# A change to a kernel

A Trainium2 kernel in Tile. Each change is traced through the code before it is run; then its result is given, and at the end why.

## The inputs

From the reference program:

~~~python
D_MODEL = 1024
BATCH = 1
SEQ = 256
DEPTH = 2
N_MIXERS = 2
ATTN_HEADS = 16
ATTN_HEAD_DIM = D_MODEL // ATTN_HEADS
ROT_DIM = ATTN_HEAD_DIM // 4
ROPE_THETA = 500000.0
MOBA_BLOCK = 256
MOBA_TOPK = 3
Q_CHUNK = 64
MLSTM_HEADS = 8
MLSTM_QK_DIM = D_MODEL // (2 * MLSTM_HEADS)
MLSTM_V_DIM = D_MODEL // MLSTM_HEADS
MLSTM_CHUNK = 64
GATE_SOFTCAP = 15.0
MLSTM_IN_WIDTH = 2 * MLSTM_HEADS * MLSTM_QK_DIM + MLSTM_HEADS * MLSTM_V_DIM + D_MODEL + 2 * MLSTM_HEADS
D_FF = ((8 * D_MODEL + 3 * 256 - 1) // (3 * 256)) * 256
RMS_EPS = 1e-6
kernel_name = "hybrid_moba_mlstm_swiglu"
_drawn_inputs = setup_inputs
def setup_inputs(seed: int = 0) -> dict:
    key = jax.random.key(seed)
    ks = jax.random.split(key, 16)
    n_attn = (DEPTH + 1) // 2
    n_mlstm = DEPTH // 2
    out_scale = (2 * DEPTH) ** -0.5
    def dense(k, shape, fan_in, scale=1.0):
        return jax.random.normal(k, shape, jnp.float32) * (scale * fan_in ** -0.5)
    def gain(k, shape):
        return 1.0 + 0.02 * jax.random.normal(k, shape, jnp.float32)
    x = jax.random.normal(ks[0], (BATCH, SEQ, D_MODEL), jnp.float32)
    attn_norm = gain(ks[1], (n_attn, D_MODEL))
    attn_w_qkv = dense(ks[2], (n_attn, D_MODEL, 3 * D_MODEL), D_MODEL)
    attn_w_o = dense(ks[3], (n_attn, D_MODEL, D_MODEL), D_MODEL, out_scale)
    mlstm_norm = gain(ks[4], (n_mlstm, D_MODEL))
    mlstm_w_in = dense(ks[5], (n_mlstm, D_MODEL, MLSTM_IN_WIDTH), D_MODEL)
    i_bias = 0.1 * jax.random.normal(ks[6], (n_mlstm, MLSTM_HEADS), jnp.float32)
    f_bias = (jnp.linspace(3.0, 6.0, MLSTM_HEADS, dtype=jnp.float32)[None, :]
              + 0.1 * jax.random.normal(ks[7], (n_mlstm, MLSTM_HEADS), jnp.float32))
    mlstm_b_gates = jnp.concatenate([i_bias, f_bias], axis=-1)
    mlstm_head_norm = gain(ks[8], (n_mlstm, D_MODEL))
    mlstm_w_out = dense(ks[9], (n_mlstm, D_MODEL, D_MODEL), D_MODEL, out_scale)
    ffn_norm = gain(ks[10], (DEPTH, D_MODEL))
    ffn_w_gate_up = dense(ks[11], (DEPTH, D_MODEL, 2 * D_FF), D_MODEL)
    ffn_w_down = dense(ks[12], (DEPTH, D_FF, D_MODEL), D_FF, out_scale)
    final_norm = gain(ks[13], (D_MODEL,))
    return {"x": x, "attn_norm": attn_norm, "attn_w_qkv": attn_w_qkv, "attn_w_o": attn_w_o,
            "mlstm_norm": mlstm_norm, "mlstm_w_in": mlstm_w_in, "mlstm_b_gates": mlstm_b_gates,
            "mlstm_head_norm": mlstm_head_norm, "mlstm_w_out": mlstm_w_out,
            "ffn_norm": ffn_norm, "ffn_w_gate_up": ffn_w_gate_up, "ffn_w_down": ffn_w_down,
            "final_norm": final_norm}
def setup_inputs(seed=0):
    import zlib
    import numpy as np
    out = dict(_drawn_inputs(seed))
    spreads = {}
    factors = {'attn_norm': 8.0,
     'mlstm_norm': 4.339,
     'mlstm_head_norm': 8.0,
     'ffn_norm': 4.773,
     'final_norm': 2.739}
    for name, (base, spread) in spreads.items():
        noise = np.random.default_rng([zlib.crc32(name.encode()), seed]).standard_normal(out[name].shape)
        drawn = base * np.exp(spread * noise) if base else spread * noise
        out[name] = __import__('jax').numpy.asarray(drawn.astype(out[name].dtype))
    for name, factor in factors.items():
        out[name] = (out[name] * factor).astype(out[name].dtype)
    return out
~~~

## The kernel

This version passes the check below.

~~~python
from contextlib import ExitStack
from heapq import heappop, heappush
from itertools import islice
import concourse.bass as bass
import concourse.tile as tile
from concourse import mybir
from concourse._compat import with_exitstack
F32 = mybir.dt.float32
F32R = mybir.dt.float32r
BF16 = mybir.dt.bfloat16
AF = mybir.ActivationFunctionType
ALU = mybir.AluOpType
PSUM = bass.MemoryType.PSUM
P = 128
S = 256
NF = 8
NJ = 22
EPS = 1e-6
LOOK = 4
WBUFS = 8
RAW = 4
LAG = 5
WARM = 16
P_POOL = ()
A_D1, A_D2, A_D3, A_D4, A_D5, A_D6, A_R, A_S = 1, 4, 1, 1, 1, 1, 3, 4
MAN = {mybir.EngineType.DVE, mybir.EngineType.Activation}
A_START, A_STEP, A_T, A_V, A_V8 = 26, 3.0, 9, 16, 66
M_START, M_STEP, M_A, M_B, M_C, M_G2, M_G3 = 32, 5.0, 2, 8, 18, 22, 26
C_COS, C_SIN, C_AMASK, C_ID = 0, 256, 512, 768
C_EMASK, C_TRIU, C_TRIS, C_ID2, C_END = 896, 1152, 1280, 1408, 1416
V_ATTN, V_FFN0, V_MLSTM, V_FFN1, V_HEAD, V_BIAS, V_END = 0, 8, 16, 24, 32, 40, 56
def unit_names():
    def each(name, ids):
        return [(name, i, h) for i in ids for h in range(2)]
    def outer(name):
        return [(name + "*", k, 0) for k in range(NF)]
    def ffn(l):
        n = outer(f"gu{l}")
        nd = 0
        for j in range(4, NJ):
            while nd <= j - LAG and j >= 6:
                n.append((f"d{l}", nd // 2, nd % 2))
                nd += 1
            n += each(f"gu{l}", [j])
        return n + [(f"d{l}", i // 2, i % 2) for i in range(nd, NJ)]
    n = outer("aqk") + each("av", (0, 1)) + each("aqk", (4, 5, 6)) + each("av", (2,)) + each("aqk", (7,))
    n += each("av", (3,)) + each("ao", range(4)) + ffn(0)
    n += outer("mqk") + each("mv", (0, 1)) + each("mo", (0, 1)) + each("mv", (2, 3)) + each("mo", (2, 3))
    n += each("mout", range(4)) + ffn(1)
    return n
@with_exitstack
def trunk_kernel(ctx: ExitStack, tc: tile.TileContext, x, w, wg, fw, tab, out):
    nc = tc.nc
    names = unit_names()
    index = {n: i for i, n in enumerate(names)}
    const = ctx.enter_context(tc.tile_pool(name="const", bufs=1))
    raw_pool = ctx.enter_context(tc.tile_pool(name="raw", bufs=RAW))
    w_pool = ctx.enter_context(tc.tile_pool(name="wsplit", bufs=WBUFS))
    xp = ctx.enter_context(tc.tile_pool(name="xp", bufs=1))
    sm = ctx.enter_context(tc.tile_pool(name="small", bufs=2))
    ps_pool = ctx.enter_context(tc.tile_pool(name="ps", bufs=4, space=PSUM))
    acc_pool = ctx.enter_context(tc.tile_pool(name="acc", bufs=4, space=PSUM))
    ctx.enter_context(tc.manual_schedule(engines={mybir.EngineType.PE}))
    def ps_tile():
        return ps_pool.tile([P, 512], F32, name="ps", tag="ps")
    def acc_tile():
        return acc_pool.tile([P, 512], F32, name="acc", tag="acc")
    warm = const.tile([P, S], BF16, name="warm")
    nc.gpsimd.memset(warm, 0.0)
    wps = acc_tile()
    for _ in range(WARM):
        nc.tensor.matmul(wps[:, 0:S], lhsT=warm[:, 0:P], rhs=warm, start=True, stop=True)
    dummy = const.tile([P, 1], F32, name="dummy")
    nc.scalar.activation(dummy, warm[:, 0:1], AF.Exp)
    XV = xp.tile([P, V_END + NF * S], F32, name="XV")
    vt = XV[:, 0:V_END]
    X = XV[:, V_END:].rearrange("p (f t) -> p f t", f=NF)
    tab_t = const.tile([P, C_END], F32, name="tab_t")
    raws = []
    split = {}
    def pieces(c):
        return (slice(0, S), slice(S, 1024)) if c == 0 else (slice(0, 1024),)
    def load(upto):
        while len(raws) < min(upto, len(names)):
            c = len(raws)
            raw = raw_pool.tile([P, 1024], F32, name="raw", tag="raw")
            if c < NF:
                o = V_END + c * S
                o = slice(o if c else 0, o + S)
                nc.sync.dma_start(out=XV[:, o], in_=x[:, o])
            for sl in pieces(c):
                nc.sync.dma_start(out=raw[:, sl], in_=w[c][:, sl])
            if c == 5:
                nc.sync.dma_start(out=tab_t, in_=tab)
            raws.append(raw)
    def prefetch(upto):
        for c in range(len(split), min(upto, len(names))):
            load(c + RAW - 1)
            wh = w_pool.tile([P, 1024], F32R, name="wh", tag="wh")
            wl = w_pool.tile([P, 1024], F32R, name="wl", tag="wl")
            cuts = (0, S, 512, 1024) if c == 0 else (0, 512, 1024) if c == 1 else (0, 1024)
            for sl in map(slice, cuts, cuts[1:]):
                nc.scalar.copy(wh[:, sl], raws[c][:, sl])
                nc.vector.tensor_sub(wl[:, sl], raws[c][:, sl], wh[:, sl].bitcast(F32))
                if c < NF and sl.start == 0:
                    n0.feed(c)
            split[c] = (wh, wl)
    def unit(name, i, h, look=LOOK):
        c = index[(name, i, h)]
        prefetch(c + 1 + look)
        return split[c]
    tcos = tab_t[:, C_COS:C_COS + S]
    tsin = tab_t[:, C_SIN:C_SIN + S]
    amask = tab_t[:, C_AMASK:C_AMASK + S]
    ident = tab_t[:, C_ID:C_ID + P]
    meancol = const.tile([P, 1], F32, name="meancol")
    nc.gpsimd.memset(meancol, 1.0 / 1024.0)
    mhalf = const.tile([P, 2], F32, name="mhalf")
    nc.gpsimd.memset(mhalf, -0.5)
    def mm(o, lhsT, rhs, start, stop):
        nc.tensor.matmul(o, lhsT=lhsT, rhs=rhs, start=start, stop=stop, skip_group_check=True)
    def mm3(o, a, b, start, stop):
        mm(o, a[0], b[0], start, False)
        mm(o, a[0], b[1], False, False)
        mm(o, a[1], b[0], False, stop)
    class Norm:
        def __init__(self, col):
            self.col = col
            self.h = xp.tile([P, NF, S], F32R, name="xh", tag="xh")
            self.l = xp.tile([P, NF, S], F32R, name="xl", tag="xl")
            self.ssum = None
            self.order = ExitStack()
        def feed(self, f):
            wc = vt[:, self.col + f:self.col + f + 1]
            nc.scalar.activation(self.h[:, f], X[:, f], AF.Copy, scale=wc)
            nc.vector.scalar_tensor_tensor(out=self.l[:, f], in0=X[:, f], scalar=wc,
                                           in1=self.h[:, f].bitcast(F32), op0=ALU.mult, op1=ALU.subtract)
        def square(self, f):
            if self.ssum is None:
                self.ssum = sm.tile([P, S], F32, name="ssum", tag="ssum", bufs=1)
                nc.gpsimd.tensor_mul(self.ssum, X[:, f], X[:, f])
            else:
                sq = sm.tile([P, S], F32, name="sq", tag="sq")
                nc.gpsimd.tensor_mul(sq, X[:, f], X[:, f])
                nc.gpsimd.tensor_add(self.ssum, self.ssum, sq)
        def mean(self):
            ms = acc_tile()
            for t in range(2):
                mm(ms[:, t:t + 1], self.ssum[:, t * P:(t + 1) * P], meancol, True, True)
            self.r = sm.tile([P, 2], F32, name="r", tag="r")
            nc.vector.tensor_scalar(self.r, ms[:, 0:2], EPS, None, op0=ALU.add)
            nc.gpsimd.tensor_tensor(out=self.r, in0=self.r, in1=mhalf, op=ALU.pow)
        def rows(self):
            pb = acc_tile()
            for t in range(2):
                nc.tensor.transpose(pb[:, t * P:(t + 1) * P], self.r[:, t:t + 1].to_broadcast([P, P]), ident)
            self.R = sm.tile([P, S], F32, name="R", tag="R")
            nc.scalar.copy(self.R, pb[:, 0:S])
        def R2(self):
            return self.R.unsqueeze(1).to_broadcast([P, 2, S])
        def x(self, f):
            return (self.h[:, f], self.l[:, f])
        def xt(self, f, t):
            return (self.h[:, f, t * P:(t + 1) * P], self.l[:, f, t * P:(t + 1) * P])
    def pair_block(name, i, n, bank):
        for k in range(NF):
            if k % 4 == 0:
                u = unit(name, i, k // 4)
            for g in range(2):
                o = (k % 4) * S + g * P
                mm3(bank[:, g * S:(g + 1) * S], (u[0][:, o:o + P], u[1][:, o:o + P]), n.x(k),
                    k == 0 and g == 0, k == NF - 1)
            yield
    def first_block(name, n):
        banks = [ps_tile() for _ in range(4)]
        for k in range(NF):
            u = unit(name + "*", k, 0)
            for i in range(4):
                for g in range(2):
                    o = i * S + g * P
                    mm3(banks[i][:, g * S:(g + 1) * S], (u[0][:, o:o + P], u[1][:, o:o + P]), n.x(k),
                        k == 0 and g == 0, k == NF - 1)
            if k == 0:
                n.order.close()
            if k == (5 if n is n0 else 4):
                n.mean()
            if k == 6:
                n.rows()
        return banks
    def tok_block(name, i0, n, evict, later):
        banks = [acc_tile() for _ in range(2)]
        for k in range(NF):
            if k % 2 == 0:
                u = unit(name, i0 + k // 4, k // 2 % 2)
            for t in range(2):
                wh, wl = (a[:, (k % 2) * 512:(k % 2 + 1) * 512] for a in u)
                mm3(banks[t], n.xt(k, t), (wh, wl), k == 0, k == NF - 1)
                yield
        later(evict, i0 // 2, banks)
    class Stream:
        def __init__(self, *gens):
            self.gens = list(gens)
            self.pos = 0
            self.queue = []
            self.count = 0
        def at(self, pos, f, *args):
            heappush(self.queue, (pos, self.count, f, args))
            self.count += 1
        def later(self, d, f, *args):
            self.at(self.pos + d, f, *args)
        def step(self):
            while self.gens:
                ready, gen = self.gens[0]
                if not ready():
                    return False
                self.gens[0] = (always, gen)
                if next(gen, self) is not self:
                    self.pos += 1
                    return True
                self.gens.pop(0)
            return False
        def run(self):
            while self.queue:
                if self.pos < self.queue[0][0] and self.step():
                    continue
                pos, _, f, args = heappop(self.queue)
                self.pos = max(self.pos, pos)
                f(*args)
            while self.step():
                pass
    def always():
        return True
    def out_tiles(acc, u, rhs, first, last, fs=range(NF)):
        for f in fs:
            o = f * P
            mm3(acc[f // 2][:, (f % 2) * S:(f % 2 + 1) * S], (u[0][:, o:o + P], u[1][:, o:o + P]), rhs,
                first and f % 2 == 0, last)
    def out_steps(acc, name, i, src):
        for b in range(4):
            if i == 0:
                acc.append(acc_tile())
            if b == 0:
                u, rhs = unit(name, i // 2, i % 2), src.pop(i)
            out_tiles(acc, u, rhs, i == 0, False, fs=(2 * b, 2 * b + 1))
            yield
    def residual(acc, b):
        xs = X[:, 2 * b:2 * b + 2].rearrange("p f t -> p (f t)")
        nc.vector.tensor_add(xs, xs, acc[b])
    def finish(acc, steps, col):
        n = Norm(col)
        n.order.enter_context(tc.manual_schedule(engines={mybir.EngineType.DVE, mybir.EngineType.Activation}))
        for b in range(4):
            for i, (u, rhs) in enumerate(steps):
                out_tiles(acc, u, rhs, False, i == len(steps) - 1, fs=(2 * b, 2 * b + 1))
            residual(acc, b)
            if b > 0:
                n.feed(2 * b - 2)
                n.feed(2 * b - 1)
        n.feed(6)
        n.feed(7)
        for f in range(NF):
            n.square(f)
        return n
    def tok_tiles(acc, u, h, t, c, last):
        sl, cs = slice(t * P, (t + 1) * P), slice(c * 512, (c + 1) * 512)
        mm3(acc[2 * t + c], (h[0][:, sl], h[1][:, sl]), (u[0][:, cs], u[1][:, cs]), False, last)
    def finish_last(acc, steps, fwb, fp):
        for t in range(2):
            ss = sm.tile([P, 4], F32, name="ss", tag="fss")
            y = fp.tile([P, 1024], F32, name="yout", tag="yout")
            for c in range(2):
                cs = slice(c * 512, (c + 1) * 512)
                for i, (u, h) in enumerate(steps):
                    tok_tiles(acc, u, h, t, c, i == len(steps) - 1)
                sq = fp.tile([P, 512], F32, name="fsq", tag="fsq")
                nc.scalar.activation(sq, acc[2 * t + c], AF.Square, scale=1.0 / 32.0, accum_out=ss[:, c:c + 1])
                if c == 0:
                    nc.vector.tensor_mul(y[:, cs], acc[2 * t], fwb[:, cs])
            nc.vector.scalar_tensor_tensor(out=ss[:, 2:3], in0=ss[:, 0:1], scalar=EPS, in1=ss[:, 1:2],
                                           op0=ALU.add, op1=ALU.add)
            nc.gpsimd.tensor_tensor(out=ss[:, 3:4], in0=ss[:, 2:3], in1=mhalf[:, 0:1], op=ALU.pow)
            for c in range(2):
                cs = slice(c * 512, (c + 1) * 512)
                if c == 0:
                    nc.scalar.activation(y[:, cs], y[:, cs], AF.Copy, scale=ss[:, 3:4])
                else:
                    nc.vector.scalar_tensor_tensor(out=y[:, cs], in0=acc[2 * t + 1], scalar=ss[:, 3:4],
                                                   in1=fwb[:, cs], op0=ALU.mult, op1=ALU.mult)
                nc.sync.dma_start(out=out[t * P:(t + 1) * P, cs], in_=y[:, cs])
    n = n0 = Norm(V_ATTN)
    prefetch(NF - 1)
    for f in range(NF):
        n.square(f)
    banks = first_block("aqk", n)
    gw = const.tile([P, NF, 16], F32, name="gw")
    nc.sync.dma_start(out=gw, in_=wg)
    gws = const.tile([P, NF, 32], F32R, name="gws")
    nc.scalar.copy(gws[:, :, 0:16], gw)
    nc.vector.tensor_sub(gws[:, :, 16:32], gw, gws[:, :, 0:16].bitcast(F32))
    emask = const.tile([P, S], BF16, name="emask")
    nc.gpsimd.tensor_copy(emask, tab_t[:, C_EMASK:C_EMASK + S])
    idb = const.tile([P, P], BF16, name="idb")
    nc.gpsimd.tensor_copy(idb, ident)
    triu = tab_t[:, C_TRIU:C_TRIU + P]
    tris = tab_t[:, C_TRIS:C_TRIS + P]
    sel = const.tile([P, 8], F32R, name="sel")
    nc.gpsimd.tensor_copy(sel, tab_t[:, C_ID2:C_ID2 + 8])
    AR = const.tile([P, 384], F32R, name="AR")
    nc.gpsimd.memset(AR.bitcast(F32), 0.0)
    def stacks(pool, mv, bufs, ubufs=2):
        u = pool.tile([P, 1024], F32R, name="u", tag="u", bufs=ubufs)
        nc.scalar.copy(u[:, 0:512], mv)
        nc.vector.tensor_sub(u[:, 512:1024], mv, u[:, 0:512].bitcast(F32))
        st = pool.tile([P, 2, 768], F32R, name="stk", tag="stk", bufs=bufs)
        for hh in range(2):
            r = slice(hh * 64, hh * 64 + 64)
            nc.sync.dma_start(out=st[0:64, hh].bitcast(F32), in_=u[r, 0:768].bitcast(F32))
            nc.sync.dma_start(out=st[64:128, hh, 0:512].bitcast(F32), in_=u[r, 512:1024].bitcast(F32))
            nc.sync.dma_start(out=st[64:128, hh, 512:768].bitcast(F32), in_=u[r, 0:256].bitcast(F32))
        return st
    def dots(o, T, a0, na, m0, nm):
        a = T[:, 256 + a0:256 + a0 + na]
        mm(o, a, T[:, m0:m0 + nm], True, False)
        mm(o, a, T[:, 512 + m0:512 + m0 + nm], False, True)
    with ExitStack() as actx:
        ap = actx.enter_context(tc.tile_pool(name="attn", bufs=3))
        ap1 = actx.enter_context(tc.tile_pool(name="attn1", bufs=1))
        Cr = ap1.tile([P, S], F32, name="Cr")
        Sr = ap1.tile([P, S], F32, name="Sr")
        nc.gpsimd.tensor_mul(Cr, tcos, n.R)
        nc.gpsimd.tensor_mul(Sr, tsin, n.R)
        VT = ap1.tile([P, 2, 16, P], F32R, name="VT")
        swap = [8 + i if i < 8 else i - 8 if i < 16 else i for i in range(32)]
        st = {}
        def rotary(hp, bank):
            b3 = bank.rearrange("p (g t) -> p g t", g=2)
            qk = ap.tile([P, 512], F32, name="qk", tag="qk", bufs=2)
            sh = ap.tile([P, 512], F32, name="sh", tag="sh", bufs=2)
            qk3, sh3 = (a.rearrange("p (g t) -> p g t", g=2) for a in (qk, sh))
            nc.vector.stream_shuffle(sh, bank, swap)
            nc.vector.tensor_mul(qk3, b3, Cr.unsqueeze(1).to_broadcast([P, 2, S]))
            nc.gpsimd.tensor_mul(sh3, sh3, Sr.unsqueeze(1).to_broadcast([P, 2, S]))
            nc.gpsimd.tensor_add(qk, qk, sh)
            def stack():
                st[hp] = stacks(ap, qk, 3)
            main.later(A_S, stack)
        def v_evict(n0, banks):
            for t in range(2):
                dst = VT[:, t, n0 * 8:n0 * 8 + 8].rearrange("p (h two) d -> p h (two d)", two=2)
                hi = dst.rearrange("p h (c d) -> p h c d", d=64)[:, :, 0::3]
                src = banks[t].rearrange("p (h two d) -> p h two d", two=2, d=64)
                nc.scalar.activation(hi, src, AF.Copy, scale=n.r[:, t:t + 1])
                for o in range(2):
                    nc.vector.scalar_tensor_tensor(out=dst[:, :, 64 + o * 64:128 + o * 64], in0=src[:, :, o],
                                                   scalar=n.r[:, t:t + 1], in1=hi[:, :, o].bitcast(F32),
                                                   op0=ALU.mult, op1=ALU.subtract)
        pr = {}
        def scores(h):
            T = st[h // 2][:, h % 2]
            sc = ps_tile()
            dots(sc[:, 0:P], T, 0, P, 0, P)
            dots(sc[:, P:384], T, P, P, 0, S)
            main.later(A_D1, softmax, h, sc)
        def softmax(h, sc):
            mx = sm.tile([P, 2], F32, name="mx", tag="mx", bufs=3)
            ss = sm.tile([P, 2], F32, name="ss", tag="ss", bufs=3)
            pt = ap.tile([P, 384], F32, name="p", tag="p", bufs=5)
            for t, sl, ms in ((1, slice(P, 384), slice(0, S)), (0, slice(0, P), slice(P, S))):
                nc.vector.tensor_tensor_reduce(out=pt[:, sl], in0=sc[:, sl], in1=amask[:, ms], scale=-0.125,
                                               scalar=3.0e38, op0=ALU.add, op1=ALU.min, accum_out=mx[:, t:t + 1])
                nc.scalar.activation(pt[:, sl], pt[:, sl], AF.Exp, bias=mx[:, t:t + 1], scale=-1.0,
                                     accum_out=ss[:, t:t + 1])
            main.later(A_D2, normalize, h, pt, ss)
        def normalize(h, pt, ss):
            nc.vector.reciprocal(ss, ss)
            for t, sl in ((0, slice(0, P)), (1, slice(P, 384))):
                if t in P_POOL:
                    nc.gpsimd.tensor_scalar(pt[:, sl], pt[:, sl], ss[:, t:t + 1], None, op0=ALU.mult)
                else:
                    nc.scalar.activation(pt[:, sl], pt[:, sl], AF.Copy, scale=ss[:, t:t + 1])
            pr[h] = pt
        pT = {}
        def transposes(h):
            pt = pr.pop(h)
            tp = ps_tile()
            for i in range(3):
                nc.tensor.transpose(tp[:, i * P:(i + 1) * P], pt[:, i * P:(i + 1) * P], ident)
            main.later(A_D3, halves, h, tp)
        def halves(h, tp):
            ph = ap.tile([P, 384], F32R, name="ph", tag="ph", bufs=3)
            pl = ap.tile([P, 384], F32R, name="pl", tag="pl", bufs=3)
            nc.scalar.copy(ph, tp[:, 0:384])
            nc.vector.tensor_sub(pl, tp[:, 0:384], ph.bitcast(F32))
            pT[h] = (ph, pl)
        ot = {}
        pair = {}
        def values(h):
            hp, hh = h // 2, h % 2
            if hh == 0:
                pair[hp] = ps_tile()
            po = pair[hp]
            c = hh * S
            a = pT.pop(h)
            mm(po[:, c:c + S], VT[:, 0, h], a[0][:, 0:S], True, False)
            mm(po[:, c:c + S], VT[:, 0, h], a[1][:, 0:S], False, False)
            mm(po[:, c + P:c + S], VT[:, 1, h], a[0][:, S:384], False, False)
            mm(po[:, c + P:c + S], VT[:, 1, h], a[1][:, S:384], False, True)
            if hh == 0:
                return
            main.later(A_D4, heads_out, hp, po)
        def heads_out(hp, po):
            o = ap.tile([P, S], F32, name="o", tag="o", bufs=2)
            for hh in range(2):
                r, q = slice(hh * 64, hh * 64 + 64), slice(64 - hh * 64, 128 - hh * 64)
                nc.scalar.copy(o[r, :], po[q, hh * S:(hh + 1) * S])
                nc.vector.tensor_add(o[r, :], po[r, hh * S:(hh + 1) * S], o[r, :])
            oh = ap.tile([P, S], F32R, name="oh", tag="oh", bufs=4)
            ol = ap.tile([P, S], F32R, name="ol", tag="ol", bufs=4)
            nc.scalar.copy(oh, o)
            nc.vector.tensor_sub(ol, o, oh.bitcast(F32))
            ot[hp] = (oh, ol)
        def qk(hp):
            b = ps_tile()
            yield from pair_block("aqk", hp, n, b)
            main.later(A_D5, rotary, hp, b)
        acc = []
        v1 = tok_block("av", 2, n, v_evict, lambda *a: main.later(A_D6, *a))
        main = Stream((always, tok_block("av", 0, n, v_evict, lambda *a: main.later(A_D6, *a))), *[(always, qk(hp)) for hp in (4, 5, 6)],
                      (always, islice(v1, 8)), (always, qk(7)), (always, v1),
                      *[((lambda hp=hp: hp in ot), out_steps(acc, "ao", hp, ot)) for hp in range(7)])
        for hp in range(4):
            main.at(A_R * hp, rotary, hp, banks[hp])
        for h in range(16):
            s0 = A_START + A_STEP * h
            main.at(s0, scores, h)
            main.at(s0 + A_T, transposes, h)
            main.at(max(s0 + A_V, A_V8 if h >= 8 else 0), values, h)
        with tc.manual_schedule(engines=MAN):
            main.run()
        n = finish(acc, [(unit("ao", 3, 1), ot.pop(7))], V_FFN0)
    def ffn(l, n, fp, col):
        hid = {}
        last_phase = col is None
        if last_phase:
            fwb = fp.tile([P, 1024], F32, name="fwb", bufs=1)
            nc.sync.dma_start(out=fwb, in_=fw)
        def post(j, bank):
            t = fp.tile([P, 512], F32, name="tgu", tag="tgu", bufs=2)
            nc.vector.tensor_mul(t.rearrange("p (g t) -> p g t", g=2), bank.rearrange("p (g t) -> p g t", g=2),
                                 n.R2())
            s = fp.tile([P, S], F32, name="sil", tag="sil", bufs=2)
            nc.scalar.activation(s, t[:, 0:S], AF.Silu)
            hd = fp.tile([P, S], F32, name="hd", tag="hd", bufs=2)
            nc.vector.tensor_mul(hd, s, t[:, S:512])
            hh = fp.tile([P, S], F32R, name="hh", tag="hh", bufs=7)
            hl = fp.tile([P, S], F32R, name="hl", tag="hl", bufs=7)
            nc.scalar.copy(hh, hd)
            nc.vector.tensor_sub(hl, hd, hh.bitcast(F32))
            hid[j] = (hh, hl)
        banks = first_block(f"gu{l}", n)
        for j in range(4):
            post(j, banks[j])
        acc = []
        def down(j):
            u = unit(f"d{l}", j // 2, j % 2)
            if not acc:
                acc.extend(acc_tile() for _ in range(4))
                if last_phase:
                    for b in range(4):
                        t, c = b // 2, b % 2
                        for i in range(4):
                            nc.tensor.matmul(acc[b][:, i * P:(i + 1) * P], lhsT=X[:, 4 * c + i, t * P:(t + 1) * P],
                                             rhs=ident, start=i == 0, stop=False, is_transpose=True,
                                             skip_group_check=True)
            if last_phase:
                for b in range(4):
                    tok_tiles(acc, u, hid[j], b // 2, b % 2, False)
                hid.pop(j)
            else:
                out_tiles(acc, u, hid.pop(j), j == 0, False)
        nd = 0
        for j in range(4, NJ):
            while nd <= j - LAG and j >= 6:
                down(nd)
                nd += 1
            b = ps_tile() if j > 4 else acc_tile()
            for _ in pair_block(f"gu{l}", j, n, b):
                pass
            post(j, b)
        last = (NJ - 2, NJ - 1) if last_phase else (NJ - 1,)
        while nd < last[0]:
            down(nd)
            nd += 1
        steps = [(unit(f"d{l}", j // 2, j % 2), hid.pop(j)) for j in last]
        if last_phase:
            return finish_last(acc, steps, fwb, fp)
        return finish(acc, steps, col)
    with tc.tile_pool(name="ffn0", bufs=2) as fp:
        n = ffn(0, n, fp, V_MLSTM)
    with ExitStack() as mctx:
        mp = mctx.enter_context(tc.tile_pool(name="ml", bufs=2))
        m1 = mctx.enter_context(tc.tile_pool(name="ml1", bufs=1))
        VV = m1.tile([P, 2, 8, 258], F32R, name="VV")
        nc.gpsimd.memset(VV[:, :, :, 128:129].bitcast(F32), 1.0)
        nc.gpsimd.memset(VV[:, :, :, 257:258].bitcast(F32), 0.0)
        og = m1.tile([P, 2, 1024], F32, name="og")
        nc.scalar.activation(dummy, dummy, AF.Exp)
        banks = first_block("mqk", n)
        mst = {}
        for hp in range(4):
            qkt = m1.tile([P, 512], F32, name=f"mqk{hp}")
            nc.vector.tensor_mul(qkt.rearrange("p (g t) -> p g t", g=2),
                                 banks[hp].rearrange("p (g t) -> p g t", g=2), n.R2())
            mst[hp] = qkt
        gp = acc_tile()
        for k in range(NF):
            for i in range(2):
                mm(gp[0:32, 0:S], gws[:, k], n.x(k)[i], k == 0 and i == 0, k == NF - 1 and i == 1)
        graw = m1.tile([32, S], F32, name="graw", tag="rows")
        nc.scalar.copy(graw, gp[0:32, 0:S])
        def v_evict2(i, banks):
            for t in range(2):
                src = banks[t].rearrange("p (h d) -> p h d", d=P)
                vh = VV[:, t, 4 * i:4 * i + 4, 0:P]
                vl = VV[:, t, 4 * i:4 * i + 4, 129:257]
                nc.scalar.activation(vh, src, AF.Copy, scale=n.r[:, t:t + 1])
                nc.vector.scalar_tensor_tensor(out=vl, in0=src, scalar=n.r[:, t:t + 1], in1=vh.bitcast(F32),
                                               op0=ALU.mult, op1=ALU.subtract)
        G = m1.tile([P, 2, 16], F32, name="G")
        logf = m1.tile([P, 2, 8], F32, name="logf")
        bias = m1.tile([P, 3, 8], F32, name="bias")
        em = m1.tile([P, 2, 8], F32, name="em")
        def gates_1():
            tp = ps_tile()
            for t in range(2):
                nc.tensor.transpose(tp[:, t * 32:(t + 1) * 32], graw[:, t * P:(t + 1) * P], ident[0:32, 0:32])
            for t in range(2):
                g = tp[:, t * 32:(t + 1) * 32]
                nc.vector.scalar_tensor_tensor(out=G[:, t], in0=g[:, 0:16], scalar=n.r[:, t:t + 1],
                                               in1=vt[:, V_BIAS:V_BIAS + 16], op0=ALU.mult, op1=ALU.add)
                nc.vector.scalar_tensor_tensor(out=G[:, t], in0=g[:, 16:32], scalar=n.r[:, t:t + 1],
                                               in1=G[:, t], op0=ALU.mult, op1=ALU.add)
            nc.scalar.activation(G, G, AF.Tanh, scale=1.0 / 15.0)
            nc.vector.tensor_scalar(G, G, 15.0, None, op0=ALU.mult)
            gf = G[:, :, 8:16]
            e = m1.tile([P, 2, 8], F32, name="ge")
            nc.vector.scalar_tensor_tensor(out=e, in0=gf, scalar=-1.0, in1=gf, op0=ALU.mult, op1=ALU.max)
            nc.scalar.activation(e, e, AF.Exp, scale=-1.0)
            d = m1.tile([P, 2, 8], F32, name="gd")
            z = m1.tile([P, 2, 8], F32, name="gz")
            nc.vector.tensor_scalar(d, e, 2.0, None, op0=ALU.add)
            nc.vector.reciprocal(d, d)
            nc.vector.tensor_mul(z, e, d)
            z2 = m1.tile([P, 2, 8], F32, name="gz2")
            nc.vector.tensor_mul(z2, z, z)
            p = m1.tile([P, 2, 8], F32, name="gpoly")
            nc.gpsimd.tensor_scalar(p, z2, 2.0 / 15.0, 2.0 / 13.0, op0=ALU.mult, op1=ALU.add)
            for c in (11, 9, 7, 5, 3, 1):
                nc.gpsimd.tensor_mul(p, p, z2)
                nc.gpsimd.tensor_scalar(p, p, 2.0 / c, None, op0=ALU.add)
            nc.gpsimd.tensor_mul(p, p, z)
            nc.vector.scalar_tensor_tensor(out=logf, in0=gf, scalar=0.0, in1=p, op0=ALU.min, op1=ALU.subtract)
        zrow = m1.tile([8, S], F32, name="zrow")
        nc.gpsimd.memset(zrow, 0.0)
        mrow = m1.tile([8, S], F32, name="mrow")
        frow = m1.tile([8, S], F32, name="frow")
        def gates_2():
            fp = ps_tile()
            mm(fp[:, 0:16], triu, logf.rearrange("p a b -> p (a b)"), True, True)
            mm(fp[:, 16:24], tris, logf[:, 0], True, True)
            nc.vector.tensor_sub(bias[:, 0:2], G[:, :, 0:8], fp[:, 0:16].rearrange("p (a b) -> p a b", a=2))
            nc.vector.tensor_add(bias[:, 2], G[:, 0, 0:8], fp[:, 16:24])
            rp = ps_tile()
            for t in range(2):
                nc.tensor.transpose(rp[0:8, t * P:(t + 1) * P], logf[:, t], ident)
                nc.tensor.transpose(rp[0:8, S + t * P:S + (t + 1) * P], G[:, t, 0:8], ident)
            rows = m1.tile([8, 512], F32, name="rows", tag="rows")
            nc.scalar.copy(rows, rp[0:8, :])
            nc.vector.tensor_tensor_scan(mrow, rows[:, 0:S], rows[:, S:512], 0.0, ALU.add, ALU.max)
            for t in range(2):
                sl = slice(t * P, (t + 1) * P)
                nc.vector.tensor_tensor_scan(frow[:, sl], rows[:, sl], zrow[:, sl], 0.0, ALU.add, ALU.add)
            nc.vector.tensor_sub(frow, frow, mrow)
            nc.scalar.copy(AR[0:8, P:384], frow)
            nc.scalar.copy(AR[0:8, 0:P], frow[:, P:S])
            nc.vector.tensor_sub(AR[32:40, P:384], frow, AR[0:8, P:384].bitcast(F32))
            nc.vector.tensor_sub(AR[32:40, 0:P], frow[:, P:S], AR[0:8, 0:P].bitcast(F32))
        def gates_3():
            mp_ = ps_tile()
            for t in range(2):
                nc.tensor.transpose(mp_[:, t * 8:(t + 1) * 8], mrow[:, t * P:(t + 1) * P], ident[0:8, 0:8])
            nc.scalar.activation(em.rearrange("p a b -> p (a b)"), mp_[:, 0:16], AF.Exp, scale=-2.0)
        pmat = {}
        def heads_e(h):
            ep = ps_tile()
            mm(ep[:, 0:384], sel[:, h:h + 1].to_broadcast([P, P]), AR, True, False)
            mm(ep[:, 0:S], idb, emask, False, True)
            E = mp.tile([P, 384], F32, name="E", tag="E", bufs=2)
            for i, b in enumerate((1, 0, 2)):
                nc.scalar.activation(E[:, i * P:(i + 1) * P], ep[:, i * P:(i + 1) * P], AF.Exp,
                                     bias=bias[:, b, h:h + 1])
            pmat[h] = E
        def heads_a(h):
            E = pmat[h]
            T = mst[h // 2][:, h % 2]
            sp = ps_tile()
            dots(sp[:, P:384], T, 0, P, 0, S)
            dots(sp[:, 0:P], T, P, P, P, P)
            nc.vector.scalar_tensor_tensor(out=E, in0=sp[:, 0:384], scalar=0.125, in1=E, op0=ALU.mult, op1=ALU.mult)
            ph = mp.tile([P, 384], F32R, name="mph", tag="mph", bufs=3)
            pl = mp.tile([P, 384], F32R, name="mpl", tag="mpl", bufs=3)
            nc.scalar.copy(ph, E)
            nc.vector.tensor_sub(pl, E, ph.bitcast(F32))
            pmat[h] = (ph, pl)
        ym = {}
        hpre = {}
        def heads_b(h, t):
            if t == 0:
                hpre[h] = (mp.tile([P, 2, 129], F32, name="hpre", tag="hpre", bufs=2),
                           sm.tile([P, 8], F32, name="hsc", tag="hsc", bufs=3))
            ph, pl = pmat[h]
            hp_, sc = hpre[h]
            sq = mp.tile([P, P], F32, name="hsq", tag="hsq", bufs=1)
            ssq, d2, rs = sc[:, 0:2], sc[:, 2:4], sc[:, 4:6]
            blocks = ((P, 0),) if t == 0 else ((S, 0), (0, 1))
            nb = ps_tile()
            for i, (o, s) in enumerate(blocks):
                mm(nb[:, 0:258], ph[:, o:o + P], VV[:, s, h], i == 0, False)
                mm(nb[:, 0:258], pl[:, o:o + P], VV[:, s, h], False, i == len(blocks) - 1)
            nc.scalar.copy(hp_[:, t], nb[:, 128:257])
            nc.vector.tensor_add(hp_[:, t, 1:129], nb[:, 0:P], hp_[:, t, 1:129])
            nc.scalar.activation(sq, hp_[:, t, 1:129], AF.Square, scale=128.0 ** -0.5, accum_out=ssq[:, t:t + 1])
            if t == 0:
                return
            nc.vector.tensor_mul(d2, hp_[:, :, 0], hp_[:, :, 0])
            nc.vector.tensor_tensor(out=d2, in0=d2, in1=em[:, :, h], op=ALU.max)
            nc.vector.scalar_tensor_tensor(out=rs, in0=d2, scalar=EPS, in1=ssq, op0=ALU.mult, op1=ALU.add)
            nc.gpsimd.tensor_tensor(out=rs, in0=rs, in1=mhalf, op=ALU.pow)
            y = mp.tile([P, 2, P], F32, name="y", tag="y", bufs=3)
            for t in range(2):
                nc.vector.scalar_tensor_tensor(out=y[:, t], in0=hp_[:, t, 1:129], scalar=rs[:, t:t + 1],
                                               in1=og[:, t, h * P:(h + 1) * P], op0=ALU.mult, op1=ALU.mult)
            ym[h] = y
        yt = {}
        def heads_c(h):
            y = ym.pop(h)
            tp = ps_tile()
            for t in range(2):
                nc.tensor.transpose(tp[:, t * P:(t + 1) * P], y[:, t], ident)
            yh = mp.tile([P, S], F32R, name="yh", tag="yh", bufs=5)
            yl = mp.tile([P, S], F32R, name="yl", tag="yl", bufs=5)
            hn = vt[:, V_HEAD + h:V_HEAD + h + 1]
            nc.scalar.activation(yh, tp[:, 0:S], AF.Copy, scale=hn)
            nc.vector.scalar_tensor_tensor(out=yl, in0=tp[:, 0:S], scalar=hn, in1=yh.bitcast(F32), op0=ALU.mult,
                                           op1=ALU.subtract)
            yt[h] = (yh, yl)
        def o_evict(i, banks):
            rh = sm.tile([P, 2], F32, name="rh", tag="rh")
            nc.vector.tensor_scalar(rh, n.r, 0.5, None, op0=ALU.mult)
            for t in range(2):
                o = og[:, t, i * 512:(i + 1) * 512]
                nc.scalar.activation(o, banks[t], AF.Tanh, scale=rh[:, t:t + 1])
                nc.vector.tensor_scalar(o, o, 0.5, 0.5, op0=ALU.mult, op1=ALU.add)
        acc = []
        main = Stream((always, tok_block("mv", 0, n, v_evict2, lambda *a: main.later(0, *a))), (always, tok_block("mo", 0, n, o_evict, lambda *a: main.later(0, *a))),
                      (always, tok_block("mv", 2, n, v_evict2, lambda *a: main.later(0, *a))), (always, tok_block("mo", 2, n, o_evict, lambda *a: main.later(0, *a))),
                      *[((lambda h=h: h in yt), out_steps(acc, "mout", h, yt)) for h in range(7)])
        def m_stacks(hp):
            mst[hp] = stacks(mp, mst[hp], 2, 1)
        main.at(2, gates_1)
        main.at(M_G2, gates_2)
        main.at(M_G3, gates_3)
        for hp in range(4):
            main.at(M_START + M_STEP * 2 * hp - 10, m_stacks, hp)
        for h in range(8):
            s0 = M_START + M_STEP * h
            main.at(s0, heads_e, h)
            main.at(s0 + M_A, heads_a, h)
            s1 = max(s0 + M_B, 65 if h >= 4 else 0)
            main.at(s1, heads_b, h, 0)
            main.at(s1 + 2, heads_b, h, 1)
            main.at(max(s0 + M_C, s1 + 6), heads_c, h)
        main.run()
        n = finish(acc, [(unit("mout", 3, 1), yt.pop(7))], V_FFN1)
    with tc.tile_pool(name="ffn1", bufs=2) as fp:
        ffn(1, n, fp, None)
def _tables():
    import numpy as np
    t = np.zeros((P, C_END), np.float32)
    pos = np.arange(S, dtype=np.float32)
    inv = np.float32(500000.0) ** (-np.arange(0, 16, 2, dtype=np.float32) / np.float32(16))
    ang = pos[:, None] * inv.astype(np.float32)[None, :]
    cos, sin = np.cos(ang).T, np.sin(ang).T
    t[:, C_COS:C_COS + S] = 1.0
    for h in (0, 64):
        t[h:h + 8, C_COS:C_COS + S] = cos
        t[h + 8:h + 16, C_COS:C_COS + S] = cos
        t[h:h + 8, C_SIN:C_SIN + S] = -sin
        t[h + 8:h + 16, C_SIN:C_SIN + S] = sin
    i, j = np.arange(P)[:, None], np.arange(P)[None, :]
    t[:, C_AMASK + P:C_AMASK + S] = np.where(j <= i, 0.0, -1e30)
    t[:, C_ID:C_ID + P] = np.eye(P)
    t[:, C_EMASK:C_EMASK + S] = np.tile(np.where(i <= j, 0.0, -30000.0), (1, 2))
    t[:, C_TRIU:C_TRIU + P] = i <= j
    t[:, C_TRIS:C_TRIS + P] = i > j
    for h in range(8):
        t[h, C_ID2 + h] = 1.0
        t[32 + h, C_ID2 + h] = 1.0
    return t
def _chunks(d):
    import numpy as np
    def cols(a, c0, c1):
        return a[:, c0:c1].reshape(8, P, c1 - c0).transpose(1, 0, 2)
    def pair(a, ca, cb, h):
        u = np.stack([cols(a, ca, ca + P), cols(a, cb, cb + P)], axis=2)
        return u[:, 4 * h:4 * h + 4].reshape(P, 1024)
    def wide(a, c0, i, h):
        k = (i % 2) * 4 + h * 2
        return cols(a, c0 + (i // 2) * 512, c0 + (i // 2) * 512 + 512)[:, k:k + 2].reshape(P, 1024)
    def rows(a, i, h):
        return a[(2 * i + h) * P:(2 * i + h + 1) * P]
    wq, wo = d["attn_w_qkv"][0], d["attn_w_o"][0]
    wi, wu = d["mlstm_w_in"][0], d["mlstm_w_out"][0]
    out = []
    pairs = {"aqk": (wq, 1024, 0), "mqk": (wi, 0, 512)}
    for l in range(2):
        pairs[f"gu{l}"] = (d["ffn_w_gate_up"][l], 0, 2816)
    for n, i, h in unit_names():
        if n.endswith("*"):
            a, ca, cb = pairs[n[:-1]]
            c = np.stack([a[i * P:(i + 1) * P, c0:c0 + 512].reshape(P, 4, P) for c0 in (ca, cb)], axis=2)
            c = c.reshape(P, 1024)
        elif n in pairs:
            a, ca, cb = pairs[n]
            c = pair(a, ca + i * P, cb + i * P, h)
        elif n == "av":
            c = wide(wq, 2048, i, h)
        elif n == "ao":
            c = rows(wo, i, h)
        elif n == "mv":
            c = wide(wi, 1024, i, h)
        elif n == "mo":
            c = wide(wi, 2048, i, h)
        elif n == "mout":
            c = rows(wu, i, h)
        else:
            c = rows(d["ffn_w_down"][int(n[1])], i, h)
        out.append(c)
    return np.stack(out)
def kernel(**inputs):
    import numpy as np
    import concourse.bacc as bacc
    from concourse.bass_utils import run_bass_kernel_spmd
    d = {k: np.asarray(v) for k, v in inputs.items()}
    def col(v):
        return v.reshape(8, P).T
    vec = np.concatenate(
        [col(d["attn_norm"][0]), col(d["ffn_norm"][0]), col(d["mlstm_norm"][0]), col(d["ffn_norm"][1]),
         col(d["mlstm_head_norm"][0]),
         np.broadcast_to(d["mlstm_b_gates"][0][None, :], (P, 16))], axis=1)
    arrays = {
        "x": np.concatenate([vec, d["x"][0].T.reshape(NF, P, S).transpose(1, 0, 2).reshape(P, NF * S)], axis=1),
        "w": _chunks(d),
        "wg": d["mlstm_w_in"][0][:, 3072:3088].reshape(NF, P, 16).transpose(1, 0, 2),
        "fw": np.broadcast_to(d["final_norm"][None, :], (P, 1024)),
        "tab": _tables(),
    }
    arrays = {k: np.ascontiguousarray(v) for k, v in arrays.items()}
    nc = bacc.Bacc("TRN2", target_bir_lowering=False, num_devices=1)
    args = [nc.dram_tensor(k, v.shape, mybir.dt.from_np(v.dtype), kind="ExternalInput").ap()
            for k, v in arrays.items()]
    args.append(nc.dram_tensor("out", (S, 1024), F32, kind="ExternalOutput").ap())
    with tile.TileContext(nc, schedule_with_timeline_sim=True) as tc:
        trunk_kernel(tc, *args)
    r = run_bass_kernel_spmd(nc, [arrays], core_ids=[0])
    return np.asarray(r.results[0]["out"]).reshape(1, S, 1024)
~~~

## The check

Each version is built for the chip and then run in the instruction-level simulator with its race detector on. The run must end, and the outputs must be finite and agree with the reference within bounds. A version can fail by a data race, a semaphore race, a deadlock, NaN or inf, wrong values, a read of memory that it has not written, or a refusal by the build. The simulator fills memory that was never written with NaN and refuses most reads of bytes that still belong to an earlier tile. Tile gives a tile its slot at its first write; tiles of one tag take their slots in the order in which the code first writes them, while other ready work may be reordered; a deadlock over slots is found when the kernel is built.

## Change 1, to the kernel above

~~~diff
--- before.py
+++ after.py
@@ -22,7 +22,8 @@
 LAG = 5
 WARM = 16
 P_POOL = ()
-A_D1, A_D2, A_D3, A_D4, A_D5, A_D6, A_R, A_S = 1, 4, 1, 1, 1, 1, 3, 4
+A_D1, A_X, A_D2, A_N, A_D3, A_L, A_D4, A_O1, A_O2 = 1, 1, 2, 1, 1, 1, 1, 1, 1
+A_O3, A_D5, A_D6, A_E, A_R, A_S, A_S2, A_W = 1, 1, 1, 1, 3, 3, 1, 1
 MAN = {mybir.EngineType.DVE, mybir.EngineType.Activation}
 A_START, A_STEP, A_T, A_V, A_V8 = 26, 3.0, 9, 16, 66
 M_START, M_STEP, M_A, M_B, M_C, M_G2, M_G3 = 32, 5.0, 2, 8, 18, 22, 26
@@ -93,21 +94,30 @@
             if c == 5:
                 nc.sync.dma_start(out=tab_t, in_=tab)
             raws.append(raw)
-    def prefetch(upto):
+    lows = []
+    def low(c, sl):
+        wh, wl = split[c]
+        nc.vector.tensor_sub(wl[:, sl], raws[c][:, sl], wh[:, sl].bitcast(F32))
+    def prefetch(upto, lag=0):
         for c in range(len(split), min(upto, len(names))):
             load(c + RAW - 1)
             wh = w_pool.tile([P, 1024], F32R, name="wh", tag="wh")
             wl = w_pool.tile([P, 1024], F32R, name="wl", tag="wl")
+            split[c] = (wh, wl)
             cuts = (0, S, 512, 1024) if c == 0 else (0, 512, 1024) if c == 1 else (0, 1024)
             for sl in map(slice, cuts, cuts[1:]):
                 nc.scalar.copy(wh[:, sl], raws[c][:, sl])
-                nc.vector.tensor_sub(wl[:, sl], raws[c][:, sl], wh[:, sl].bitcast(F32))
+                lows.append((c, sl))
+                if len(lows) > lag:
+                    low(*lows.pop(0))
                 if c < NF and sl.start == 0:
                     n0.feed(c)
-            split[c] = (wh, wl)
+        while len(lows) > lag:
+            low(*lows.pop(0))
+    wlag = [0]
     def unit(name, i, h, look=LOOK):
         c = index[(name, i, h)]
-        prefetch(c + 1 + look)
+        prefetch(c + 1 + look, wlag[0])
         return split[c]
     tcos = tab_t[:, C_COS:C_COS + S]
     tsin = tab_t[:, C_SIN:C_SIN + S]
@@ -307,16 +317,21 @@
     nc.gpsimd.tensor_copy(sel, tab_t[:, C_ID2:C_ID2 + 8])
     AR = const.tile([P, 384], F32R, name="AR")
     nc.gpsimd.memset(AR.bitcast(F32), 0.0)
-    def stacks(pool, mv, bufs, ubufs=2):
+    def stacks(pool, mv, bufs, ubufs=2, later=None):
         u = pool.tile([P, 1024], F32R, name="u", tag="u", bufs=ubufs)
         nc.scalar.copy(u[:, 0:512], mv)
-        nc.vector.tensor_sub(u[:, 512:1024], mv, u[:, 0:512].bitcast(F32))
         st = pool.tile([P, 2, 768], F32R, name="stk", tag="stk", bufs=bufs)
-        for hh in range(2):
-            r = slice(hh * 64, hh * 64 + 64)
-            nc.sync.dma_start(out=st[0:64, hh].bitcast(F32), in_=u[r, 0:768].bitcast(F32))
-            nc.sync.dma_start(out=st[64:128, hh, 0:512].bitcast(F32), in_=u[r, 512:1024].bitcast(F32))
-            nc.sync.dma_start(out=st[64:128, hh, 512:768].bitcast(F32), in_=u[r, 0:256].bitcast(F32))
+        def rest():
+            nc.vector.tensor_sub(u[:, 512:1024], mv, u[:, 0:512].bitcast(F32))
+            for hh in range(2):
+                r = slice(hh * 64, hh * 64 + 64)
+                nc.sync.dma_start(out=st[0:64, hh].bitcast(F32), in_=u[r, 0:768].bitcast(F32))
+                nc.sync.dma_start(out=st[64:128, hh, 0:512].bitcast(F32), in_=u[r, 512:1024].bitcast(F32))
+                nc.sync.dma_start(out=st[64:128, hh, 512:768].bitcast(F32), in_=u[r, 0:256].bitcast(F32))
+        if later is None:
+            rest()
+        else:
+            later(rest)
         return st
     def dots(o, T, a0, na, m0, nm):
         a = T[:, 256 + a0:256 + a0 + na]
@@ -342,18 +357,22 @@
             nc.gpsimd.tensor_mul(sh3, sh3, Sr.unsqueeze(1).to_broadcast([P, 2, S]))
             nc.gpsimd.tensor_add(qk, qk, sh)
             def stack():
-                st[hp] = stacks(ap, qk, 3)
+                st[hp] = stacks(ap, qk, 3, later=lambda f: main.later(A_S2, f))
             main.later(A_S, stack)
-        def v_evict(n0, banks):
+        def v_evict(n0, banks, part=0):
             for t in range(2):
                 dst = VT[:, t, n0 * 8:n0 * 8 + 8].rearrange("p (h two) d -> p h (two d)", two=2)
                 hi = dst.rearrange("p h (c d) -> p h c d", d=64)[:, :, 0::3]
                 src = banks[t].rearrange("p (h two d) -> p h two d", two=2, d=64)
-                nc.scalar.activation(hi, src, AF.Copy, scale=n.r[:, t:t + 1])
+                if part == 0:
+                    nc.scalar.activation(hi, src, AF.Copy, scale=n.r[:, t:t + 1])
+                    continue
                 for o in range(2):
                     nc.vector.scalar_tensor_tensor(out=dst[:, :, 64 + o * 64:128 + o * 64], in0=src[:, :, o],
                                                    scalar=n.r[:, t:t + 1], in1=hi[:, :, o].bitcast(F32),
                                                    op0=ALU.mult, op1=ALU.subtract)
+            if part == 0:
+                main.later(A_E, v_evict, n0, banks, 1)
         pr = {}
         def scores(h):
             T = st[h // 2][:, h % 2]
@@ -368,11 +387,16 @@
             for t, sl, ms in ((1, slice(P, 384), slice(0, S)), (0, slice(0, P), slice(P, S))):
                 nc.vector.tensor_tensor_reduce(out=pt[:, sl], in0=sc[:, sl], in1=amask[:, ms], scale=-0.125,
                                                scalar=3.0e38, op0=ALU.add, op1=ALU.min, accum_out=mx[:, t:t + 1])
+            main.later(A_X, exps, h, pt, mx, ss)
+        def exps(h, pt, mx, ss):
+            for t, sl in ((1, slice(P, 384)), (0, slice(0, P))):
                 nc.scalar.activation(pt[:, sl], pt[:, sl], AF.Exp, bias=mx[:, t:t + 1], scale=-1.0,
                                      accum_out=ss[:, t:t + 1])
-            main.later(A_D2, normalize, h, pt, ss)
+            main.later(A_D2, recip, h, pt, ss)
+        def recip(h, pt, ss):
+            nc.vector.reciprocal(ss, ss)
+            main.later(A_N, normalize, h, pt, ss)
         def normalize(h, pt, ss):
-            nc.vector.reciprocal(ss, ss)
             for t, sl in ((0, slice(0, P)), (1, slice(P, 384))):
                 if t in P_POOL:
                     nc.gpsimd.tensor_scalar(pt[:, sl], pt[:, sl], ss[:, t:t + 1], None, op0=ALU.mult)
@@ -390,8 +414,11 @@
             ph = ap.tile([P, 384], F32R, name="ph", tag="ph", bufs=3)
             pl = ap.tile([P, 384], F32R, name="pl", tag="pl", bufs=3)
             nc.scalar.copy(ph, tp[:, 0:384])
+            pT[h] = (ph, pl)
+            main.later(A_L, lows_p, h, tp)
+        def lows_p(h, tp):
+            ph, pl = pT[h]
             nc.vector.tensor_sub(pl, tp[:, 0:384], ph.bitcast(F32))
-            pT[h] = (ph, pl)
         ot = {}
         pair = {}
         def values(h):
@@ -413,10 +440,18 @@
             for hh in range(2):
                 r, q = slice(hh * 64, hh * 64 + 64), slice(64 - hh * 64, 128 - hh * 64)
                 nc.scalar.copy(o[r, :], po[q, hh * S:(hh + 1) * S])
+            main.later(A_O1, out_sum, hp, po, o)
+        def out_sum(hp, po, o):
+            for hh in range(2):
+                r = slice(hh * 64, hh * 64 + 64)
                 nc.vector.tensor_add(o[r, :], po[r, hh * S:(hh + 1) * S], o[r, :])
+            main.later(A_O2, out_split, hp, o)
+        def out_split(hp, o):
             oh = ap.tile([P, S], F32R, name="oh", tag="oh", bufs=4)
             ol = ap.tile([P, S], F32R, name="ol", tag="ol", bufs=4)
             nc.scalar.copy(oh, o)
+            main.later(A_O3, out_low, hp, o, oh, ol)
+        def out_low(hp, o, oh, ol):
             nc.vector.tensor_sub(ol, o, oh.bitcast(F32))
             ot[hp] = (oh, ol)
         def qk(hp):
@@ -436,7 +471,10 @@
             main.at(s0 + A_T, transposes, h)
             main.at(max(s0 + A_V, A_V8 if h >= 8 else 0), values, h)
         with tc.manual_schedule(engines=MAN):
+            wlag[0] = A_W
             main.run()
+            wlag[0] = 0
+            prefetch(len(split))
         n = finish(acc, [(unit("ao", 3, 1), ot.pop(7))], V_FFN0)
     def ffn(l, n, fp, col):
         hid = {}
~~~

### Trace

1. Hunks in diff order.
 - Constants: stage distances; `A_D2` 4→2, `A_S` 4→3, new `A_E`, `A_L`, `A_W` and others at 1.
 - `prefetch`/`low`: the `wl` subtraction may trail the `wh` copy by `lag`; tags `raw`, `wh`, `wl`.
 - `stacks`: the `u` low half and six DMAs move into `rest()`; tags `u`, `stk`, and `qk` as its source.
 - `rotary`: passes `later` with `A_S2`.
 - `v_evict`: split into part 0 (ACT, high halves of `VT`) and part 1 (DVE, low halves).
 - `softmax`/`exps`/`recip`/`normalize`: one chain cut in four; `p`, `mx`, `ss`.
 - `halves`/`lows_p`: `ph` first, `pl` one position later; holds a `ps` bank longer.
 - `heads_out`/`out_sum`/`out_split`/`out_low`: `o`, `oh`, `ol`, and the `pair` bank.
 - The run: `wlag[0] = A_W`, then 0 and a flush.

2. Weight lag: can a matmul be written before its `wl`? With lag 1, handling chunk c appends c and emits `low(c-1)`. `unit` for chunk u calls `prefetch(u+5, 1)`, so the chunk pending is u+4 at least, while the caller uses u. Raw reuse: on chunk c, `load(c + 3)` makes raws up to c+2, whose slot in four is that of c-2. `low(c-2)` was emitted while c-1 was handled. Closed, and `prefetch(len(split))` empties the list after the run. At the start lag is 0, so every copy is followed by its subtraction before `n0.feed`, and `split[c]` is set ahead of `low`.

3. Stream clock. All start positions are whole numbers (26 + 3.0h). Heap keys are `(pos, count, ...)`, so equal positions go by push order; `main.at` events from setup have lower counts than any event pushed by `main.later` during the run. Generators advance pos by 1 per yield, and a finished generator calls `later` at the current pos.
 Tally: av0 gives 16 yields (ends at 16), `qk(4)` 24, `qk(5)` 32, `qk(6)` 40, `islice(v1, 8)` 48, `qk(7)` 56, the rest of v1 64.

4. `stacks` chain. `rotary(0)` at 0, `stack` at 3, `rest` at 4; `scores(0)` at 26. For hp 4: rotary 25, stack 28, rest 29, `scores(8)` at 50. For hp 7: rotary 57, stack 60, rest 61, `scores(14)` at 68. Does `qk` (two slots) get overwritten? `rotary(2)` at 6 follows `rest` of hp 0 at 4. The `u` of hp 5 is copied at 36 and reuses the slot of hp 3, whose DMAs wait for `scores(1)` at 29, already written. Closed.

5. Softmax chain for head h with s0: scores s0, softmax +1, exps +2, recip +4, normalize +5, transposes +9. `pr[h]` exists in time. `p` has five slots, lives 8 positions, one head per 3. `mx` and `ss` have three: head h+3 starts at +9, past +5. Operands are unchanged. Closed.

6. `halves` at s0+10, `lows_p` at s0+11, `values` at s0+16: `pl` is written first. `values` pops `pT[h]` only after `lows_p` read it. Closed.

7. PSUM `ps` banks: four. The longer lives are tp (+9 to +11) and the pair bank (values even to `out_sum`, 5 positions). The crowded place is pos 53: the bank of `qk(7)` (from 48 to rotary 57), the pair bank from `values(2)` at 48 (`out_sum` at 53, a late count), then `transposes(6)` and `scores(9)`. That makes four. At 54, `values(4)` follows `out_sum`, with `qk(7)`, tp(6) and sc(9) live: four again. At 56 tp(6) was freed at 55. The demand fits four, so no deadlock follows from these lines.

8. Output chain: `heads_out`, `out_sum`, `out_split`, `out_low` follow one position apart; `ot[hp]` is set only in `out_low`, and the `out_steps` gates test `hp in ot`. The final `ot.pop(7)` is after the queue drains. Closed.

9. `v_evict`, first call: av0 finishes at 16, part 0 at 17, part 1 at 18. `values(0)` is at 26 + 16 = 42. The low halves of heads 0 to 7 are written well ahead. Closed for this half.

10. `v_evict`, second call: v1 finishes on the step taken at pos 64, so `main.later(A_D6, ...)` puts part 0 at 65. Part 0 then runs `main.later(A_E, v_evict, n0, banks, 1)` at pos 65, so part 1 is keyed 66 with a run-time count.
 `values(8)` was set by `max(s0 + A_V, A_V8 if h >= 8 else 0)`: s0 = 50, 50 + 16 = 66.0, A_V8 = 66, so its key is 66 with a setup-time count. Is part 1 still popped first? 66 equals 66.0, so the count decides, and `values(8)` is popped first. Before the diff both `VT` halves were written in the event at 65, ahead of 66; `A_V8` was not raised.
 Could the step tally be off by one? Every generator ahead of `out_steps` is `always` ready, so pos rises by exactly one per yield, and events at or below pos are drained before each step. `islice` ends without consuming a ninth item. The tally holds.

11. What `values(8)` reads: `mm(po[:, c:c + S], VT[:, 0, h], a[0][:, 0:S], True, False)` takes all 128 columns of `VT[:, 0, 8]`. In a head pair, `hi` takes 64-column groups 0 and 3 of the 256 and part 1 writes columns 64:192. So for head 8 columns 0:64 are high and 64:128 low. At that point in program order columns 64:128 have no writer: only part 0 has touched heads 8 to 15. Tile derives its dependencies from traced order, so the later DVE write waits for the matmul as a write after a read; nothing makes the matmul wait for it.

12. What is in those bytes? `VT` is in the `attn1` pool with one buffer, and no earlier pool was closed, so its bytes were not another tile's. `VT` is already placed by the writes for heads 0 to 7. The unwritten columns therefore hold the simulator's NaN fill. As the stationary operand they make rows 64:128 of `po` NaN for head 8. `out_sum` adds `po[r]` and the copied `o[r]`, so o of pair 4 becomes NaN; it goes through `wo` into all features of X. The race detector has no ground, since the two accesses are ordered, only in the wrong direction.

13. Weighing. Only the tie at 66 fails, and it does so on every schedule, because the emission order is fixed in Python. The cause is a read of bytes not yet written; since such bytes are filled with NaN and refusal is for an earlier tile's bytes, the visible failure is forecast as NaN, with the unwritten-read class as the near alternative. A tight bank fit (step 7) is the only lesser doubt.

Verdict before the run: it produces NaN or inf (chance of passing: 4 in 100).

### Result

The version read memory that it had not written, or went out of bounds.

~~~text
RuntimeError: Attempt to read data for sbuf tensor VT_468 (id: 70) accessed memory that's partially uninitialized
~~~

## Trying a fix

Steps 10 and 11 of the trace already found this fault. `VT_468` (id 70) is the tile `VT`; "partially uninitialized" fits head 8's unwritten columns 64:128. `values(8)` must be keyed after part 1's 66, so `A_V8` becomes 67 and the split at `A_E` stays.

~~~diff
--- before.py
+++ after.py
@@ -26,5 +26,5 @@
 A_O3, A_D5, A_D6, A_E, A_R, A_S, A_S2, A_W = 1, 1, 1, 1, 3, 3, 1, 1
 MAN = {mybir.EngineType.DVE, mybir.EngineType.Activation}
-A_START, A_STEP, A_T, A_V, A_V8 = 26, 3.0, 9, 16, 66
+A_START, A_STEP, A_T, A_V, A_V8 = 26, 3.0, 9, 16, 67
 M_START, M_STEP, M_A, M_B, M_C, M_G2, M_G3 = 32, 5.0, 2, 8, 18, 22, 26
 C_COS, C_SIN, C_AMASK, C_ID = 0, 256, 512, 768
~~~

Part 1 is popped at 66 and `values(8)` at 67; `values(9)` stays at 69. `halves(11)`, which reuses head 8's `ph` slot, also comes at 69. At 67 only `tp` of head 10 and the pair bank hold `ps`, and three banks are live at 68. Part 1 still precedes the third output accumulator. The remaining risk is a second fault that the simulator's early stop hid, for instance in the longer bank lives near 53. Chance of passing: 91 in 100.

The patched version passed the check.

The run confirms the order; the patched version was not run on a chip. It cures the fault and keeps the split, giving up one position for `values(8)`. "must be keyed after part 1's 66" holds only while part 1 stays at 66: `A_E` at 0 puts part 1 at 65, another place to mend. "that the simulator's early stop hid" does not suit bank lives near 53: the failing version was built, and slot deadlocks are found then.

## Why change 1 failed

The rule is the simulator's: it refuses most reads of bytes never written. Before the change one event at 65 wrote both halves, so `A_V8` at 66 was enough. On a chip (not run) the code orders the write after the matmul, so the matmul would use whatever bytes lie there: harmful there too. The message does not name the instruction; of the reads of `VT`, only those in `values(8)` are emitted before the writer of some of their bytes.

The trace in hindsight. The forecast named the right cause but the wrong symptom: it expected NaN, and the run stopped at the read itself. Steps 10 and 11 decided it and hold.

Step 13 is false in "refusal is for an earlier tile's bytes": the simulator also refuses never-written bytes, as the result shows. Step 12 is false in "o of pair 4 becomes NaN": the run ended at the read, and even by its own path only rows 0:64, head 8's, would take it.

The pass of the patched version bears out the tie in step 10. The build of the failing version bears out the conclusion of step 7, since a deadlock over slots is found when the kernel is built.

To carry over. When one event that wrote a whole operand is split into two queued positions, recompute the last writer's position against the fixed position of its first reader, and at a tie read the queue's tie-break.
